# A change to a kernel

A Trainium2 kernel in raw Bass. Each change is traced through the code before it is run; then its result is given, and at the end why.

## The inputs

From the reference program:

~~~python
D_MODEL = 1024
BATCH = 1
SEQ = 256
DEPTH = 1
HEAD_DIM = 64
MIX_WIDTH = D_MODEL
WIDTH_A = MIX_WIDTH // 2
WIDTH_B = MIX_WIDTH - WIDTH_A
N_HEADS_A = WIDTH_A // HEAD_DIM
DIFF_V_DIM = 2 * HEAD_DIM
N_HEADS_B = WIDTH_B // DIFF_V_DIM
DILATED_PATTERNS = ((128, 1), (512, 4), (2048, 16))
D_FF = 2816
CONV_WIDTH = 3
NUM_BUCKETS = 32
MAX_DISTANCE = 2048
N_BIAS_HEADS = N_HEADS_A + N_HEADS_B
Q_BLOCK = 128
EPS = 1e-6
NEG = -1e30
PROJ_WIDTH = 3 * WIDTH_A + 2 * N_HEADS_B * 2 * HEAD_DIM + WIDTH_B
CTX_LEN = 256
GRID_W = 64
MIX_WIDTH_2 = D_MODEL
HY_WIDTH = MIX_WIDTH_2 // 2
HG_WIDTH = MIX_WIDTH_2 - HY_WIDTH
HG_HEADS = 4
HG_HEAD_DIM = HG_WIDTH // HG_HEADS
HY_ORDER = 2
HY_SHORT = 3
HY_BANDS = 16
HY_POS_DIM = 2 * HY_BANDS + 1
HY_FILTER_HIDDEN = 64
HY_DECAY_TARGET = 1e-2
HY_FAST_DECAY = 0.3
HY_SLOW_DECAY = 1.5
HY_WINDOW_SHIFT = 0.05
CHUNK = 64
N_EXPERTS = 16
CAPACITY_FACTOR = 2
EXPERT_FF = 2 * D_MODEL
IN_COLS = 3 * HY_WIDTH + 5 * HG_WIDTH
def setup_inputs(seed=0):
    out = dict(first_inputs(seed))
    for name, value in second_inputs(seed + 1).items():
        if name != "x":
            out[name + "_2"] = value
    return out
def setup_inputs(seed=0):
    import zlib
    import numpy as np
    out = dict(_drawn_inputs(seed))
    spreads = {}
    factors = {'norm1_g': 3.06,
     'q_norm_a': 7.298,
     'k_norm_a': 8.0,
     'q_norm_b': 6.647,
     'k_norm_b': 6.339,
     'lambda_k1': 7.873,
     'lambda_q2': 8.0,
     'lambda_k2': 8.0,
     'conv_b': 4.768,
     'ctx_2': 8.0,
     'c_ctx_2': 8.0,
     'ada_b_2': 3.243,
     'norm1_g_2': 3.586,
     'hy_conv_b_2': 8.0,
     'hy_freq1_2': 8.0,
     'hy_freq2_2': 8.0,
     'hy_norm_g_2': 6.25,
     'hg_lb_2': 8.0,
     'hg_norm_g_2': 8.0,
     'norm2_g_2': 6.467}
    for name, (base, spread) in spreads.items():
        noise = np.random.default_rng([zlib.crc32(name.encode()), seed]).standard_normal(out[name].shape)
        drawn = base * np.exp(spread * noise) if base else spread * noise
        out[name] = __import__('jax').numpy.asarray(drawn.astype(out[name].dtype))
    for name, factor in factors.items():
        out[name] = (out[name] * factor).astype(out[name].dtype)
    return out
~~~

## The kernel

This version passes the check below. Parts that the changes do not touch are left out, as marked.

~~~python
from contextlib import ExitStack
import numpy as np
import concourse.bass as bass
from concourse import mybir
F32 = mybir.dt.float32
U32 = mybir.dt.uint32
ACT = mybir.ActivationFunctionType
ALU = mybir.AluOpType
AX = mybir.AxisListType
P = 128
D = 1024
T = 256
TT = T // P
KT = D // P
# ... lines 15 to 33 left out
SQ_ID, SQ_ONE, SQ_BLK, SQ_COL, NSQ = 0, P, 2 * P, 3 * P, 3 * P + CAP
A_C, A_CCTX, A_BADA, A_G1, A_G2, A_QA, A_KA, A_QB, A_KB, A_SUB, A_C2, NA = 0, 8, 16, 64, 72, 80, 81, 82, 83, 84, 85, 93
B_ADA, B_G1, B_G2, B_HB, B_HW, B_HN, B_GN, B_B1, B_F1, B_B2, B_F2, B_LB, NB = 0, 48, 56, 64, 76, 112, 116, 117, 118, 119, 120, 121, 137
C_B, C_W0, NC_ = 0, 44, 88
D_W1, D_W2, ND = 0, 44, 88
O_A, O_B, O_SEL, NCOLS = 0, NA, NA + NB, NA + NB + 25
NCONV = NC_ + ND
WIN2 = (0, 1, 2, 3, 6, 7, 10, 11, 12, 13, 4, 5, 14, 15, 8, 9)
HY_U, Q_U, F_U, G_U, I_U = (0, 1, 2, 3, 4, 5), (6, 7), (10, 11, 12, 13), (14, 15), (8, 9)
CTX_U = F_U + I_U
NCTX = 12
GRAM_BANK = (2, 2, 2, 0, 2, 0, 2, 0, 2)
NG = len(GRAM_BANK)
NORM2_FILL = (0, 1, 2, 3, 4, 5)
# ... lines 48 to 53 stand in the diff
    "lambda": ("lam_dot", "lam_exp", "lam_row", "lam_done"),
    "hyena_norm": ("hy_inv", "hy_rstd", "y_normed", "y_turned", "hyena_done"),
    "gate_bound": ("lb_diff", "lb_exp"),
    "hgrn_norm": ("hgrn_done", "o_sq", "o_inv", "o_rstd", "o_normed", "o_turned", "hgrn_ready"),
    "router": ("logits_part", "logits_copied", "logits_done", "row_inv", "row_rstd"),
    "routing": ("router_arg", "router_exp", "affinities", "aff_turned", "places", "places_turned", "first_hot", "places_kept"),
    "final_norm": ("final_inv0", "final_rstd0", "final_inv1", "final_rstd1"),
    "ctx_norm": ("ctx_sq", "ctx_part", "ctx_sum", "ctx_inv", "ctx_rstd"),
    "filter": ("filt_windowed", "filt_abs", "filt_ready"),
}
NORMS = ("n1", "n2", "n3")
AGAIN = {"up_inputs": ("HF_done", 8), "up_sums": ("filt_summed", 2), "up_sum3": ("qk_rstd", 2), "heads_spread": ("w3_done", 8),
         "up_first": ("qk_sum", 2), "up_second": ("w3_done", 10), "up_third": ("scores_done", 16),
         "up_top": ("qk_inv", 2), "up_right": ("max_ready", 16), "up_corner": ("qk_ready", 8),
# ... lines 68 to 74 stand in the diff
        u += [("ada2", m) for m in WUP_FILL.get(i, ())]
    for i in range(FT // 2):
        u += [("wdn", i)]
        u += [("cin", CTX_U[CTX_FILL[i]])] if i in CTX_FILL else []
    u += [("ada2", m) for m in NORM3_FILL]
    u += [("win2", i) for i in WIN2]
    u += [("wout2", i) for i in range(4)]
    return u
def accumulators():
    j = [("xT", "dve")] * 4
    j += [("sin1", "dve"), ("sin2", "dve")] + [("w3", "dve")] * 4
    for i in range(12):
        j.append(("win", "act"))
# ... lines 88 to 98 left out
def constants():
    f = np.float32
    r, c = np.arange(P)[:, None], np.arange(P)[None, :]
    sq0 = np.concatenate([r == c, np.ones((P, P)), r // HD == c // HD, 1 + c[:, 0:CAP] + 0 * r], axis=1).astype(f)
# ... lines 103 to 131 left out
    win = (np.exp(-tl * deltas[None, :]) + f(0.05)).astype(f)
    sel = (np.arange(P)[:, None] == 32 * (np.arange(8) // 2)[None, :] + (np.arange(8) % 2)[None, :]).astype(f)
    sel = np.concatenate([sel, (np.arange(P)[:, None] % 32 == np.arange(NE + 1)[None, :]).astype(f)], axis=1)
    return {"k_sel": sel, "k_sq0": sq0, "k_sq": sq.transpose(1, 0, 2), "k_oh": oh, "k_cnt": cnt.astype(f),
            "k_dft": dft, "k_z": z.T, "k_win": win.reshape(P, TT, C)}
# ... lines 137 to 169 left out
def two_blocks_kernel(nc, a, out):
# ... lines 171 to 184 left out
    unit_jobs = {"win", "wout", "wup", "win2", "wout2", "wdn"}
    ctx = ExitStack()
    with ctx:
        def sb(name, shape, dt=F32):
            return ctx.enter_context(nc.sbuf_tensor(name, shape, dt))
        class Sems(dict):
            def __missing__(self, name):
                if name in CHAIN_OF:
                    return self[CHAIN_OF[name]]
                if name in AGAIN:
                    return self[AGAIN[name][0]]
                self[name] = ctx.enter_context(nc.semaphore(name))
                return self[name]
        S = Sems()
# ... lines 199 to 204 left out
        more = sb("more", [P, 4096])
        colC, colD = more[:, 0:NC_], more[:, NC_:NCONV]
# ... lines 207 to 224 left out
        ident, ones, blk = sq0[:, SQ_ID:SQ_ID + P], sq0[:, SQ_ONE:SQ_ONE + P], sq0[:, SQ_BLK:SQ_BLK + P]
# ... lines 226 to 230 left out
        dftE, t12, ohw = at(88, 2, TT, P), at(92, 512), at(94, 512)
        sinew, relw = at(64, T + 3 * 64), at(66, 12)
        zw, w1w, w2w = sinew[0:33, 0:T], sinew[0:33, T:T + 64], sinew[0:64, T + 64:T + 192]
        lamw = HR[:, 0, 0, 0:4 * HD].rearrange("p (a b) -> p a b", a=4)
        skipw = HR[:, 1, :, :]
        habs = at(32, TT, 4, C)
        qk, vnat = at(0, 8, 2, T), at(52, TT, D)
        sS, sE, sC = at(24, 2, 2, T), at(28, 2, 2, T), at(32, 2, 2, T)
        pT, oT = at(38, 2, 4, P), at(42, KT, T)
        sqq, rq = at(68, 2, 512), at(72, 2, 512)
        sqh = [at(kb, 512) for kb in (68, 70, 72, 74, 64, 66, 48, 50)]
# ... lines 242 to 247 stand in the diff
        aT, tconv = at(60, FT, T), at(0, 2, 4, T)
        masks, dft, unat = at(0, NL, P), at(16, 4, TT, P), at(24, TT, 3 * C)
        Y, y1, y2, znat, tcv = at(36, 2, TT, C), at(44, TT, C), at(48, TT, C), at(52, TT, C), at(56, 2, 2, T)
        qT, gateT, fT, U, vx, ksum = at(60, HG, T), at(64, HG, T), at(68, 2, HG, T), at(76, 2, TT, C), at(92, TT, C), at(88, HG, T)
        fC, uC, kC, vC = at(24, 2, HG, T), at(32, 2, HG, T), at(44, 2, TT, C), at(52, TT, C)
        uA, uB, Sst, AT = [at(4, HG, T), at(20, HG, T)], at(8, HG, T), at(84, 2, HG, P), at(76, TT, HG, T)
        vT = hc.rearrange("p (d h) t -> p d h t", d=2)
        ynat, ysq, osq, onat, yTg = at(88, TT, C), at(68, TT, C), at(68, TT, C), at(72, TT, C), at(88, HG, T)
        xsq, x2 = at(80, KT, T), hn.rearrange("p k t -> p (k t)").rearrange("p (t d) -> p t d", t=TT)
        Hf, If = side[:, 3 * T:3 * T + 4 * C], side[:, 3 * T + 4 * C:3 * T + 8 * C]
        EARLY = (side[:, 0:1024], side[:, 3 * T + 3 * C:3 * T + 5 * C])
# ... lines 259 to 284 left out
        MODROWS = [("ada", i) for i in range(24)] + [("ada2", i) for i in range(24)]
        def mod_rows(g):
            if g == 0:
                return X[:, 1, :], HI[:, 1, 0, :]
            return (L[:, 2, :], modrA) if g < 3 else (X[:, 1, :], modrB)
        csil = small[:, 0:8]
# ... lines 291 to 314 left out
        def again(eng, name, n):
            eng.wait_ge(S[name], AGAIN[name][1] + n)
# ... lines 317 to 336 left out
        PAIR = (more[:, :], at(32, 4096), at(48, 4096), two_slots(4), at(16, 4096), at(0, 4096), two_slots(6), at(64, 4096), two_slots(0), two_slots(2),
# ... lines 338 to 344 left out
        def pair_landed(eng, g):
            eng.wait_ge(S[f"pair{g % NPAIR}_landed"], 16 * (g // NPAIR + 1))
        def paired_rows(v, k):
            return v[:, 256 * (k // 2):256 * (k // 2) + 256].rearrange("p (m x) -> p x m", x=2)[:, k % 2, :]
        def landed(eng, n):
            eng.wait_ge(S[f"slot{n % RING}_landed"], 16 * (n // RING + 1))
# ... lines 351 to 358 left out
        UNIT_SRC = {"ada": "w_ada", "ada2": "ada_w_2", "win": "w_in", "wout": "w_out", "wup": "w_up",
# ... lines 360 to 365 left out
        def _(sp):
# ... lines 367 to 369 left out
            def expert_pair(g):
                e, q = g // NQ, g % NQ
                w, j = (w13[q % 2], q // 2) if q < NP13 else (w2, q - NP13)
                if g < LASTG:
                    sp.dma_start(PAIR[g % NPAIR], w[e, j, :, :]).then_inc(S[f"pair{g % NPAIR}_landed"], 16)
                    return
                sp.dma_start(mslot(g, 0), w[e, j, :, 0:2048]).then_inc(S[f"pair{g % NPAIR}_landed"], 16)
                for c in range(2):
                    sp.dma_start(mslot(g, 1)[:, c * D:c * D + D], w[e, j, :, 2048 + c * D:2048 + c * D + D]).then_inc(S[f"last_half{c}_landed"], 16)
            sp.dma_start(xnat[:, :, :], a["x"].rearrange("b (t p) d -> p (b t) d", p=P)).then_inc(S["x_landed"], 16)
            for n, (kind, i) in enumerate(units):
# ... lines 381 to 385 left out
                elif kind in ("ada", "ada2"):
# ... lines 387 to 392 left out
                sp.dma_start(dst, src).then_inc(S[f"slot{n % RING}_landed"], 16)
# ... lines 394 to 426 left out
            sp.dma_start(mslot(NPAIR, 1), w13[0][1, 0, :, 2048:4096]).then_inc(S[f"pair{NPAIR % NPAIR}_landed"], 16)
# ... lines 428 to 433 left out
                for n in range(2):
                    sp.wait_ge(S["out_ready"], 2 * t + n + 1)
                    sp.dma_start(out[0, t * P:t * P + P, n * 512:n * 512 + 512], outw[:, t, n * 512:n * 512 + 512]).then_inc(S["out_stored"], 16)
            sp.wait_ge(S["out_stored"], 32 * TT)
        @block.gpsimd
        def _(pool):
            def load(dst, src, name):
                pool.dma_start(dst, src).then_inc(S[name], 16)
            load(relw[0:32, :], a["rel_bias"], "small_landed")
            load(ohw[0:32, :], a["k_oh"], "small_landed")
            for i, name in enumerate(("lambda_q1", "lambda_k1", "lambda_q2", "lambda_k2")):
# ... lines 445 to 458 stand in the diff
            nc.gpsimd.tensor_copy(cond2.rearrange("p k (r c) -> p k r c", c=2), csil2.unsqueeze(2).broadcast_to([P, KT, 16, 2])
                                  ).then_inc(S["cond_repeated"], 1)
            pool.wait_ge(S["scores_done"], 16)
            def ada_load(j):
# ... lines 463 to 469 stand in the diff
                w, v = upsum[n % 3], lambda m, k: up_weights(n, m, k)
                up_landed(pool, n)
                if n >= 3:
                    again(pool, "up_second", n - 2)
                G(w[:, 0, :, :], v(1, 0), v(1, 1), ALU.add).then_inc(S["up_sums"], 1)
                again(pool, "up_sums", 3 * n + 1)
                G(w[:, 1, :, :], w[:, 0, :, :], v(0, 0), ALU.subtract).then_inc(S["up_sums"], 1)
# ... lines 477 to 482 stand in the diff
                if n == 1:
                    again(pool, "up_inputs", 2)
# ... lines 485 to 491 stand in the diff
            pool.wait_ge(S["Y_ready"], 2)
            pool.wait_ge(S["second_mods"], 3)
            pool.wait_ge(S["last_gain"], 1)
            pool.dma_start(rw[:, :, :], a["p_router"]).then_inc(S["router_landed"], 16)
            for dst, src in ((gainP, gainH), (shiftP, shiftH)):
                for hh in range(2):
                    for x in range(2):
                        pool.dma_start(dst[64 * hh:64 * hh + 64, 4 * x:4 * x + 4], src[x:P:2, 4 * hh:4 * hh + 4]).then_inc(S["pairs_dealt"], 16)
            nc.gpsimd.memset(rowcol, 0.0).then_inc(S["row_column"], 1)
            pool.wait_ge(S["row_column"], 1)
            nc.gpsimd.memset(rowcol[:, NE:NE + 1], 1.0).then_inc(S["row_column"], 1)
# ... lines 503 to 511 left out
                                        aff[:, :, e].unsqueeze(3).broadcast_to([P, TT, 4, CAP]), ALU.mult).then_inc(S["gates_spread"], 1)
            reached(pool, "places_kept")
            gates_of(slice(0, 1))
            with pool.Fori(0, NE - 1) as i:
                pool.wait_ge(S["gates_turned"], i + 1)
                pool.wait_ge(S["places_spread"], i + 1)
                gates_of(bass.ds(i + 1, 1))
        @block.scalar
        def _(act):
            A = nc.scalar.activation
            def load(dst, src, name):
                act.dma_start(dst, src).then_inc(S[name], 16)
# ... lines 524 to 530 stand in the diff
                for i in range(4):
                    out_of_bank(act, last_job, i)
                    A(hn[:, 2 * i:2 * i + 2, :], hT[:, 2 * i:2 * i + 2, :], ACT.Square).then_inc(S["norm_squares"], 1)
            act.wait_ge(S["cols_landed"], 16)
            A(csil, colA[:, A_C:A_C + 8], ACT.Silu)
            A(csil2[:, :, 0], colA[:, A_C2:A_C2 + 8], ACT.Silu)
# ... lines 537 to 544 stand in the diff
                    act.wait_ge(S["mod_cols_done"], g)
                src, dst = mod_rows(g)
                A(dst, src, ACT.Copy).then_inc(S["mod_rows_copied"], 1)
            def sine(i):
                act.wait_ge(S["sin_arg"], i + 1)
                A(sint[0:64 * i + 64, 2 * i + 1, :], sint[0:64 * i + 64, 2 * i, :], ACT.Sin).then_inc(S["sin_out"], 1)
            sine(0)
            act.wait_ge(S["norm_inverse"], 1)
            A(rs[:, 2, :], rs[:, 1, :], ACT.Sqrt).then_inc(S["norm_root"], 1)
            sine(1)
            copy_mod_rows(0)
            for k in range(KT):
# ... lines 557 to 571 left out
            def raw(i, u):
                j = pos["win"][i]
                act.wait_ge(S["unit_done"], upos[("win", i)] + 1)
# ... lines 575 to 585 left out
            for i in range(12):
                if i == 5:
                    root(0)
                if i == 11:
                    root(1)
                    A(idle, ones[:, 0:1], ACT.Exp)
# ... lines 592 to 610 left out
            def context_squares(i):
                act.wait_ge(S["unit_done"], upos[("win", 11)] + 1)
# ... lines 613 to 617 left out
            for p in range(NP_ + 2):
# ... lines 619 to 629 left out
                        e.then_inc(S["exp_ready"], 1)
                if 1 <= p <= NP_:
                    q = p - 1
                    b = q % 2
                    act.wait_ge(S["inv_ready"], q + 1)
                    for i in range(2 if q < 8 else 1):
                        last = A(sC[:, b, i, :], sC[:, b, i, :], ACT.Copy, scale=rz[:, 2 * b + i:2 * b + i + 1])
                    last.then_inc(S["probs_scaled"], 1)
                if p >= 2:
                    q = p - 2
                    act.wait_ge(S["probs_turned"], q + 1)
                    if q >= 2:
# ... lines 642 to 649 stand in the diff
            for g in range(2):
                A(sqq[:, g, :], oT[:, 4 + 2 * g:6 + 2 * g, :].rearrange("p a b -> p (a b)"), ACT.Square).then_inc(S["sub_sq"], 1)
            for g in range(2):
                act.wait_ge(S["sub_inv"], g + 1)
                A(rq[:, g, :], rq[:, g, :], ACT.Sqrt).then_inc(S["sub_rstd"], 1)
            reached(act, "ctx_inv")
            A(rsc[:, :], rs[:, 1, :], ACT.Sqrt).then_inc(S["ctx_rstd"], 1)
            def norm_act(tag, last_job, shift):
                squares(last_job)
                act.wait_ge(S["norm_inverse"], NORMS.index(tag) + 1)
                A(rs[:, 2, :], rs[:, 1, :], ACT.Sqrt).then_inc(S["norm_root"], 1)
                for k in range(KT):
# ... lines 662 to 668 stand in the diff
                    again(act, "up_corner", n - 2)
                A(upkept[n % 3], L[:, pos["wup"][n] % 4, T:2 * T], ACT.Copy).then_inc(S["up_copied"], 1)
            def first_taps(n):
                i, g = UPS[n]
                j = pos["wup"][n]
                act.wait_ge(S["unit_done"], upos[("wup", i + g * (FT // 2))] + 1)
                if n >= 4:
                    act.wait_ge(S["ffn_act"], i - 1)
                for m in range(2):
                    c = 2 * (i + g * (FT // 2)) + m
                    A(tconv[:, i % 2, 2 * g + m, :], L[:, j % 4, m * T:m * T + T], ACT.Identity,
                      bias=colC[:, C_B + c:C_B + c + 1], scale=colD[:, D_W1 + c:D_W1 + c + 1]).then_inc(S["tap1"], 1)
            for s_ in range(NUP + 3):
                if s_ >= 3:
                    first_taps(s_ - 3)
                if s_ == 7:
                    copy_mod_rows(3)
# ... lines 686 to 703 left out
            for c in range(6):
                if c == 3:
                    copy_mod_rows(4)
# ... lines 707 to 721 left out
            copy_mod_rows(5)
# ... lines 723 to 790 left out
            A(idle, ones[:, 0:1], ACT.Sqrt)
# ... lines 792 to 796 left out
            A(idle, ones[:, 0:1], ACT.Exp)
# ... lines 798 to 817 left out
            A(idle, ones[:, 0:1], ACT.Sqrt)
# ... lines 819 to 826 left out
        def _(dve):
# ... lines 828 to 833 left out
            def done(ins, name):
                ins.then_inc(S[name], 1)
            dve.wait_ge(S["cols_landed"], 16)
            dve.wait_ge(S["cond_ready"], 1)
            done(V.tensor_copy(cond1a, csil.unsqueeze(2).broadcast_to([P, KT, 32])), "cond_repeated")
# ... lines 839 to 841 left out
            def sine_arg(i):
                b, f, nm = ((B_B1, B_F1, "sin1"), (B_B2, B_F2, "sin2"))[i]
                dve.wait_ge(S[nm + "_done"], 1)
                n = 64 * i + 64
                arg, kk = sint[0:n, 2 * i, :], rs[0:n, 1, :]
                done(V.tensor_scalar(arg, L[0:n, pos[nm][0] % 4, 0:T], colB[0:n, b:b + 1], colB[0:n, f:f + 1],
                                     ALU.add, ALU.mult), "lin_emptied_by_dve")
                out_of_bank(dve, nm)
                if i == 1:
                    dve.wait_ge(S["norm_root"], 1)
                link(V.tensor_scalar(kk, arg, 1.0 / TWO_PI, ROUND, ALU.mult, ALU.add))
                link(V.tensor_scalar(kk, kk, -ROUND, None, ALU.add))
                for part in (PI2_A, PI2_B, PI2_C):
# ... lines 855 to 861 stand in the diff
                    done(V.tensor_tensor(hf[:, t, q, :], L[:, pos["w3"][n] % 4, :], winw[:, t, :], ALU.mult), "lin_emptied_by_dve")
                if n0 == 4:
                    out_of_bank(dve, "w3", 7)
                    for o in range(2):
                        last = V.memset(hf[0:1, 0, 2 * o + 1, :], 0.0)
                    done(last, "filt_windowed")
                    reached(dve, "filt_windowed")
            sine_arg(0)
            V.tensor_scalar(qgain[:, 0:1], colA[:, A_QA:A_QA + 1], HD ** -0.5, None, ALU.mult)
            V.tensor_copy(qgain[:, 1:2], colA[:, A_KA:A_KA + 1])
            V.tensor_scalar(qgain[:, 2:3], colA[:, A_QB:A_QB + 1], HD ** -0.5, None, ALU.mult)
# ... lines 873 to 925 left out
                    V.tensor_tensor(h[:, o, 0, :], bank, h[:, o, 1, :], ALU.add)
                    e_, o_ = (bank, h[:, o, 1, :]) if i == 0 else (h[:, o, 1, :], bank)
                    done(V.tensor_tensor(h[:, o, 1, :], e_, o_, ALU.subtract), "lin_emptied_by_dve")
            def head_inverse(n):
                dve.wait_ge(S["qk_sum"], n + 1)
                dve.wait_ge(S["qk_raw"], 4 * n + 4)
                link(V.tensor_scalar(hinv[n], X[:, 0, :], 1.0 / HD, EPS, ALU.mult, ALU.add))
                done(V.reciprocal(hinv[n], hinv[n]), "qk_inv")
            def head_scales(n):
                again(dve, "heads_spread", n + 1)
                for u in range(4 * n, 4 * n + 4):
# ... lines 937 to 942 stand in the diff
            for i in range(2):
                last = V.tensor_tensor_reduce(lamw[0:1, 2 * i, :], lamw[0:1, 2 * i, :], lamw[0:1, 2 * i + 1, :], 1.0, 0.0,
                                              ALU.mult, ALU.add, lamr[:, i:i + 1])
            done(last, "lam_dot")
# ... lines 947 to 952 stand in the diff
            reached(dve, "lb_exp")
            link(V.tensor_tensor(lbc, bnd[:, 0:8], bnd[:, 8:16], ALU.add))
            link(V.reciprocal(lbc, lbc))
            link(V.tensor_tensor(lbc, bnd[:, 0:8], lbc, ALU.mult))
# ... lines 957 to 972 stand in the diff
            def pair_max(p):
                isb, b, t = p >= 8, p % 2, (p % 8) % 2
                x = (p % 8) // 2
                dve.wait_ge(S["scores_done"], p + 1)
                w0 = P * (1 - t)
                if p >= 2:
                    dve.wait_ge(S["exp_ready"], 2 * p - 2)
                for i in range(2):
                    h = NHA + x if isb else 2 * x + i
                    last = V.tensor_tensor_reduce(sS[:, b, i, :], X[:, 2 * b + i, 0:T], biasW[:, h, w0:w0 + T], 1.0, -3e38,
                                                  ALU.add, ALU.max, mx[:, 2 * b + i:2 * b + i + 1])
# ... lines 984 to 1072 left out
                                                      ALU.mult, ALU.add)
                    done(last, "lin_emptied_by_dve")
                    norm_partial(kind, i)
                out_of_bank(dve, kind, 3)
            residual("wout", lambda k: mod1[:, 16 + k:17 + k])
            def norm_dve(tag, g):
                dve.wait_ge(S["norm_sum"], NORMS.index(tag) + 1)
                link(V.tensor_scalar(rs[:, 0, :], X[:, 0, 0:T], 1.0 / D, EPS, ALU.mult, ALU.add))
                done(V.reciprocal(rs[:, 1, :], rs[:, 0, :]), "norm_inverse")
                dve.wait_ge(S["norm_root"], NORMS.index(tag) + 1)
                for k in range(KT):
                    done(V.scalar_tensor_tensor(hn[:, k, :], hT[:, k, :], gain[:, g, k:k + 1], rs[:, 2, :], ALU.mult, ALU.mult), "norm_scaled")
# ... lines 1085 to 1095 stand in the diff
                else:
                    done(V.scalar_tensor_tensor(asum, awide[j % 3], c_, asum, ALU.mult, ALU.add), "ada_summed")
            def up_inputs():
                B = lambda k, t: hn[:, 4 * k:4 * k + 4, t * P:t * P + P]
                dve.wait_ge(S["norm_ready"], KT + 4)
                done(V.tensor_tensor(upin[:, 0, :, :], B(0, 1), B(0, 0), ALU.subtract), "up_inputs")
                dve.wait_ge(S["norm_ready"], 2 * KT)
                again(dve, "up_inputs", 1)
                done(V.tensor_tensor(upin[:, 1, :, :], B(1, 1), upin[:, 0, :, :], ALU.subtract), "up_inputs")
                done(V.tensor_tensor(upin[:, 2, :, :], B(1, 1), B(0, 1), ALU.subtract), "up_inputs")
                again(dve, "up_inputs", 2)
                done(V.tensor_tensor(upin[:, 3, :, :], B(1, 0), upin[:, 1, :, :], ALU.subtract), "up_inputs")
# ... lines 1108 to 1114 left out
            def up_top(n):
                again(dve, "up_copied", n + 1)
                done(V.tensor_tensor(up_bank(n, 0, 0), up_bank(n, 0, 0), upkept[n % 3][:, 0:P], ALU.add), "up_top")
            def up_right(n):
                again(dve, "up_second", n + 1)
                v = uppart[:, (n % 2) * P:(n % 2) * P + P]
                link(V.tensor_tensor(v, up_bank(n, 1, 0), upkept[n % 3][:, P:T], ALU.add))
                done(V.tensor_tensor(up_bank(n, 0, 1), up_bank(n, 0, 1), v, ALU.add), "up_right")
            def up_corner(n):
                again(dve, "up_third", n + 1)
                done(V.tensor_tensor(up_bank(n, 1, 1), up_bank(n, 1, 0), upkept[n % 3][:, P:T], ALU.add), "up_corner")
            def taps(n):
# ... lines 1127 to 1132 stand in the diff
                    u_ = L[:, j % 4, m * T:m * T + T]
                    last = V.scalar_tensor_tensor(o_[:, 1:T], u_[:, 0:T - 1], colC[:, C_W0 + c:C_W0 + c + 1], o_[:, 1:T], ALU.mult, ALU.add)
                link(last)
                for m in range(2):
                    c = 2 * (i + g * (FT // 2)) + m
                    o_ = tconv[:, i % 2, 2 * g + m, :]
                    u_ = L[:, j % 4, m * T:m * T + T]
                    last = V.scalar_tensor_tensor(o_[:, 0:T - 1], u_[:, 1:T], colD[:, D_W2 + c:D_W2 + c + 1], o_[:, 0:T - 1], ALU.mult, ALU.add)
                done(last, "lin_emptied_by_dve")
            def gated(i):
                dve.wait_ge(S["gate_silu"], i + 1)
                done(V.tensor_tensor(aT[:, 2 * i:2 * i + 2, :], tconv[:, i % 2, 2:4, :], tconv[:, i % 2, 0:2, :], ALU.mult), "ffn_act")
# ... lines 1145 to 1164 left out
            for j in range(len(SUMMED)):
# ... lines 1166 to 1352 left out
            link(V.tensor_tensor_scan(run, ones[0:NE, 0:1].broadcast_to([NE, T]), sel, 0.0, ALU.mult, ALU.add))
# ... lines 1354 to 1406 left out
        def _(pe):
# ... lines 1408 to 1428 left out
            def sum_squares():
                for k in range(KT):
                    if k % 2 == 0:
                        pe.wait_ge(S["norm_squares"], k // 2 + 1)
                    last = MM(X[:, 0, 0:T], ones, hn[:, k, :], start=(k == 0), stop=(k == KT - 1))
                last.then_inc(S["norm_sum"], 1)
            def sum_partial(n):
                pe.wait_ge(S["norm_partial"], n)
                pe.wait_ge(S["norm_squares"], 4 * n + 4)
                for k in (0, KT - 2, KT - 1):
                    last = MM(X[:, 0, 0:T], ones, hn[:, k, :], start=(k == 0), stop=(k == KT - 1))
                last.then_inc(S["norm_sum"], 1)
            def normed(n):
                waited = []
                def tile(k):
                    if k not in waited:
                        waited.append(k)
                        pe.wait_ge(S["norm_ready"], n * KT + k + 1)
                    return hn[:, k, :]
                return tile
            def mod_products(m):
# ... lines 1450 to 1456 stand in the diff
                cond = (cond1a if g == 0 else cond1b if g < 3 else cond2)[:, k, :]
                for c in range(4):
                    last = MM(mod_rows(g)[0][32 * c:32 * c + 32, :], cond, slot(n)[:, c * 512:c * 512 + 512],
# ... lines 1460 to 1470 stand in the diff
                if g == 2:
                    pe.wait_ge(S["mods_ready"], 1)
                if g >= 4:
                    pe.wait_ge(S["second_mods"], g - 3)
                for h in range(4):
                    last = nc.tensor.transpose(mod_turned(g)[:, h * P:h * P + P], mod_rows(g)[1][:, h * P:h * P + P], ident)
# ... lines 1477 to 1483 stand in the diff
                    MM(aux("w3", n), parity(sint[h0:h0 + 64, 3, :], t), w3w[h0:h0 + 64, q % 2, :], start=True, stop=True).then_inc(S["w3_done"], 1)
            def filter_sums():
                pe.wait_ge(S["filt_summed"], 2)
                for o in range(2):
                    bank = aux("l1", o)
                    MM(bank, ones, habs[:, 1, o, :], start=True, stop=True).then_inc(S["l1_done"], 1)
            def filter_spectra(o):
                reached(pe, "filt_ready")
                pe.wait_ge(S["dftE_landed"], 16)
                for i in range(4):
                    MM(aux("HF", 4 * o + i), dftE[:, i // 2, i % 2, :], hsd[:, o, i % 2, i // 2, :], start=True, stop=True).then_inc(S["HF_done"], 1)
# ... lines 1495 to 1514 left out
            def sum_heads(n):
                pe.wait_ge(S["lin_emptied_by_act"], emptied[pos["win"][3 if n == 0 else 9]][1])
# ... lines 1517 to 1519 left out
                for q in range(4):
                    last = MM(X[32 * q:32 * q + 32, 0, :], two, sqh[4 * n + q], start=True, stop=True, skip_group_check=True)
# ... lines 1522 to 1529 left out
            mod_products(0)
            pe.wait_ge(S["sin_out"], 1)
            MM(aux("sin2")[:, 0:T], w2w, sint[0:64, 1, :], start=True, stop=True).then_inc(S["sin2_done"], 1)
            for m in range(1, 8):
                mod_products(m)
# ... lines 1535 to 1540 left out
            for i in range(12):
                if i in (4, 5, 10, 11):
                    tokens("win", i, pos["win"][i], hn, 0)
# ... lines 1544 to 1547 left out
                    tokens("win", i, pos["win"][i], hn, 1)
                else:
                    features("win", i, pos["win"][i], h1)
# ... lines 1551 to 1560 left out
                if i == 3:
                    reached(pe, "lam_row")
                    MM(aux("lam")[:, 0:1], ones[0:1, :], lamr[:, 1:2], start=True, stop=True).then_inc(S["lam_done"], 1)
# ... lines 1564 to 1584 left out
            def pv(p):
# ... lines 1586 to 1588 left out
                    pe.wait_ge(S["o_copied"], p)
                if isb:
                    for kt in range(TT):
                        last = MM(PVB, vnat[:, kt, C + x * P:C + x * P + P], pT[:, b, kt, :], start=(kt == 0), stop=(kt == 1), skip_group_check=True)
                else:
                    for i in range(2):
                        for kt in range(TT):
                            last = MM(PVB[HD * i:HD * i + HD, :], vnat[:, kt, (2 * x + i) * HD:(2 * x + i) * HD + HD], pT[:, b, 2 * i + kt, :],
                                      start=(kt == 0), stop=(kt == 1), skip_group_check=True)
                last.then_inc(S["pv_done"], 1)
            pe.wait_ge(S["qk_ready"], 8)
# ... lines 1600 to 1612 stand in the diff
                    mod_columns(1)
                if p >= 1:
                    pv(p - 1)
                if p == 15:
                    mod_columns(2)
            def norm_sums():
                for g in range(2):
                    pe.wait_ge(S["sub_sq"], g + 1)
                    MM(X[:, g, :], ones, sqq[:, g, :], start=True, stop=True).then_inc(S["sub_sum"], 1)
                reached(pe, "ctx_part")
                MM(X[:, 2, 0:T], ones, rs[:, 0, :], start=True, stop=True).then_inc(S["ctx_sum"], 1)
            pe.wait_ge(S["probs_copied"], 16)
            pe.wait_ge(S["o_copied"], 16)
            pe.wait_ge(S["mods_ready"], 2)
            for ks in (range(4), range(4, KT)):
                for i in range(4):
# ... lines 1629 to 1632 left out
                    for m in range(2):
                        for k in ks:
                            if i == 0 and m == 0 and k in (4, 6):
                                pe.wait_ge(S["sub_ready"], (k - 2) // 2)
                            last = MM(L[:, j % 4, m * T:m * T + T], w[:, k, m * P:m * P + P], oT[:, k, :],
                                      start=(k == 0 and m == 0), stop=(k == KT - 1), skip_group_check=True)
# ... lines 1639 to 1642 left out
            for m in NORM2_FILL[:2]:
                mod_products(24 + m)
            sum_partial(1)
            for m in NORM2_FILL[2:]:
                mod_products(24 + m)
            h2 = normed(1)
            def up_product(out, w, x, first=False):
                for k in range(4):
                    last = MM(out, w[:, k, :], x(k), start=(first and k == 0), stop=True, skip_group_check=True)
# ... lines 1652 to 1698 left out
            for s_ in range(NUP + 2):
# ... lines 1700 to 1719 left out
                if s_ in (3, 5):
                    mod_products(24 + WUP_FILL[(s_ - 3) // 2][0])
# ... lines 1722 to 1737 left out
            def down(i, kk, m):
                w = slot(upos[("wdn", i)]).rearrange("p (k n) -> p k n", k=2)
                return MM(L[:, pos["wdn"][m // 2] % 4, (m % 2) * T:(m % 2) * T + T], w[:, kk, m * P:m * P + P], aT[:, 2 * i + kk, :],
                          start=(i == 0 and kk == 0 and m % 2 == 0), stop=(i == FT // 2 - 1 and kk == 1), skip_group_check=True)
            for i in range(FT // 2 - 2):
# ... lines 1743 to 1750 left out
                if i == 3:
                    mod_fold(4)
# ... lines 1753 to 1773 left out
            mod_fold(5)
            for m in NORM3_FILL:
                mod_products(24 + m)
# ... lines 1777 to 1892 left out
            def wout2_part(i, ks):
# ... lines 1894 to 1897 left out
                for m in range(2):
                    for k in ks:
                        last = MM(L[:, j % 4, m * T:m * T + T], w[:, k, m * P:m * P + P], yTh[:, k, :] if k < HG else yTg[:, k - HG, :],
                                  start=(k == 0 and m == 0), stop=(k == KT - 1), skip_group_check=True)
# ... lines 1902 to 1913 left out
            def router_part(i):
                out_of_bank(pe, "wout2", i)
                def quarter(g, w, v):
                    return MM(X[32 * g:32 * g + 32, 1, 0:T], w, v, start=(i == 0), stop=(i == 3), skip_group_check=True)
# ... lines 1918 to 1924 left out
            def token_major(n):
                lin_free(pe, pos["xnat"][n])
                out_of_bank(pe, "wout2", 2 * (n % 2) + 1)
                for q in range(4):
                    t, k = n // 2, 4 * (n % 2) + q
                    last = MM(XB[n][:, q * P:q * P + P], hT[:, k, t * P:t * P + P], ident, start=(q == 0), stop=True, skip_group_check=True)
# ... lines 1931 to 1933 left out
            MM(BIASB, ones, bsb, start=True, stop=True).then_inc(S["bias_done"], 1)
# ... lines 1935 to 1953 left out
            for part in range(2):
                pe.wait_ge(S["ranked"], 1 + 2 * part)
                for k in range(4 * part, 4 * part + 4):
                    h0 = HD * (k // 4)
                    last = MM(X[h0:h0 + HD, 2, (k % 4) * P:(k % 4) * P + P], ones[:, 0:HD], dg[:, k, :], start=True, stop=True)
# ... lines 1959 to 1964 left out
            def expert_pick(e):
                for t in range(TT):
                    for q in range(4):
                        last = MM(PICKB[CAP * q:CAP * q + CAP, :], ohx[:, t, :], x2[:, t, T * q:T * q + T], start=(t == 0), stop=(t == TT - 1),
                                  skip_group_check=True)
# ... lines 1970 to 1998 left out
            def expert_down(e, g0):
# ... lines 2000 to 2004 left out
                for u in range(16, EU):
# ... lines 2006 to 2009 left out
                    for c in range(2):
                        if g == LASTG and x == 1:
                            pe.wait_ge(S[f"last_half{c}_landed"], 16)
# ... lines 2013 to 2020 left out
            def expert_scatter(e):
                pe.wait_ge(S["expert_gates"], e + 1)
                pe.wait_ge(S["expert_y"], e + 1)
                for t in range(TT):
                    for n in range(2):
                        h0 = HD * n
                        MM(XB[2 * t + n], ge[h0:h0 + HD, t, :], ys[h0:h0 + HD, :], start=False, stop=True, skip_group_check=True
# ... lines 2028 to 2041 left out
INPUTS = ["x", "c", "w_ada", "b_ada", "norm1_g", "w_in", "q_norm_a", "k_norm_a", "q_norm_b", "k_norm_b", "rel_bias",
# ... lines 2043 to 2047 left out
def kernel(**inputs):
# ... lines 2049 to 2057 left out
    laid = [("p_cols", cols), ("p_conv", conv), ("p_router", router_rows(inputs["router_w_2"])), ("p_sine", sine), ("p_third", third),
# ... lines 2059 to 2069 left out
~~~

## The check

Each version is built for the chip and then run in the instruction-level simulator with its race detector on. The run must end, and the outputs must be finite and agree with the reference within bounds. A version can fail by a data race, a semaphore race, a deadlock, NaN or inf, wrong values, a read of memory that it has not written, or a refusal by the build. The simulator fills memory that was never written with NaN and refuses most reads of bytes that still belong to an earlier tile. The race detector takes semaphore waits and drains, with what follows from them, as order. Queue order serves between TensorE's matmuls and transposes, except in the row-tile case below; on another engine it does not order a compute instruction's write after an earlier compute instruction's read, whatever the distance. It also counts as data races, when nothing orders them, two engines on one PSUM bank and 32-partition quadrant, reads included; two matmuls from different row tiles of one tiling mode into one bank and quadrant; and two Pool instructions in which different Q7 cores both read or both write the same 16 partitions, the cores being counted from each operand's start partition. A wait on an engine's compute instruction covers its earlier compute instructions. Most reads of SBUF or PSUM bytes last written under another tensor's name are refused, padding included.

## Change 1, to the kernel above

~~~diff
--- before.py
+++ after.py
@@ -48,6 +48,9 @@
 WUP_FILL = {0: (6,), 1: (7,)}
 SUMMED = (8, 9, 10, 11, 12, 13, 14, 15, 16, 17, 18, 19, 20, 21, 22)
 WDN_SUMMED = 2
+FIRST_SUMMED = (8, 9, 10, 11, 12, 13, 14, 15)
+NFS = len(FIRST_SUMMED)
+ATT_FILL = {1: 16, 3: 17, 5: 18, 7: 19, 9: 20, 11: 21, 12: 22, 13: 23}
 CTX_FILL = {1: 1, 2: 2, 3: 3, 5: 4, 6: 5}
 NORM3_FILL = (23,)
 CHAINS = {
@@ -68,7 +71,7 @@
          "up_copied": ("qk_raw", 8), "ada2_landed": ("counts_landed", 16)}
 CHAIN_OF = {step: chain for chain, steps in CHAINS.items() for step in steps}
 def units_of():
-    u = [("ada", i) for i in range(8)] + [("win", i) for i in range(12)] + [("ada", i) for i in range(8, 24)]
+    u = [("ada", i) for i in range(8)] + [("win", i) for i in range(12)] + [("ada", i) for i in range(16, 24)]
     u += [("wout", i) for i in range(4)] + [("ada2", m) for m in NORM2_FILL]
     for i in range(FT // 2):
         u += [("wup", i)] + ([("cin", CTX_U[0])] if i == FT // 2 - 1 else []) + [("wup", FT // 2 + i)]
@@ -242,6 +245,7 @@
         hinv = (at(76, 512), at(16, 512))
         each, eachc = at(18, P), at(18.5, 2)
         modrA, modrB = at(60, 512), at(40, 512)
+        awide1, asum1 = more[:, 0:2048], more[:, 2048:4096]
         awide, asum = (at(8, 2048), at(16, 2048), at(0, 2048)), at(82, 2048)
         cond1a, cond1b, cond2 = HI[:, 1, 1, 0:256].rearrange("p (k r) -> p k r", k=KT), at(94, KT, 32), at(92, KT, 32)
         rsc = at(95, T)
@@ -445,14 +449,25 @@
                 load(lamw[0:1, i, :], a[name], "small_landed")
             load(skipw[0:1, :, :], a["hy_bias_2"], "small_landed")
             pool.wait_ge(S["slot7_landed"], 16)
+            def first_load(j):
+                if j:
+                    pool.wait_ge(S["ada_summed"], j)
+                q, k = FIRST_SUMMED[j] // KT, FIRST_SUMMED[j] % KT
+                load(awide1, a["w_ada"][0, k * P:k * P + P, 2048 * q:2048 * q + 2048], "ada0_landed")
+            first_load(0)
             load(hc[:, :, :], a["p_ctx"], "ctx_landed")
             load(dftE[:, :, :, :], a["k_dft"][:, 0:2, :, :], "dftE_landed")
             load(cntW[:, :], a["k_cnt"], "counts_landed")
+            first_load(1)
             reached(pool, "filt_abs")
             G = nc.gpsimd.tensor_tensor
             G(habs[:, 0, :, :], habs[:, 0, :, :], habs[:, 1, :, :], ALU.add).then_inc(S["filt_summed"], 1)
             pool.wait_ge(S["filt_summed"], 1)
             G(habs[:, 1, 0:2, :], habs[:, 0, 0:4:2, :], habs[:, 0, 1:4:2, :], ALU.add).then_inc(S["filt_summed"], 1)
+            for j in range(2, NFS):
+                first_load(j)
+            pool.wait_ge(S["ada_summed"], NFS)
+            load(more[:, 0:NCONV], a["p_conv"], "ada1_landed")
             pool.wait_ge(S["rel_stored"], 16)
             pool.wait_ge(S["cond_ready"], 1)
             nc.gpsimd.tensor_copy(cond1b, csil.unsqueeze(2).broadcast_to([P, KT, 32])).then_inc(S["cond_repeated"], 1)
@@ -463,7 +478,7 @@
                 if j == 2:
                     pool.wait_ge(S["ffn_act"], FT // 2)
                 if j >= 3:
-                    pool.wait_ge(S["ada_summed"], j - 2)
+                    pool.wait_ge(S["ada_summed"], NFS + j - 2)
                 q, k = SUMMED[j] // KT, SUMMED[j] % KT
                 pool.dma_start(awide[j % 3], a["ada_w_2"][0, k * P:k * P + P, 2048 * q:2048 * q + 2048]).then_inc(S[f"ada{j % 3}_landed"], 16)
             def up_sums(n):
@@ -477,6 +492,7 @@
                 again(pool, "up_sums", 3 * n + 2)
                 G(w[:, 3, :, :], v(0, 1), w[:, 1, :, :], ALU.subtract).then_inc(S["up_sums"], 1)
             ada_load(0)
+            pool.wait_ge(S["ada1_landed"], 16)
             ada_load(1)
             pool.wait_ge(S["o_copied"], 16)
             for n in range(NUP):
@@ -485,7 +501,7 @@
                 up_sums(n)
             for j in range(2, len(SUMMED)):
                 ada_load(j)
-            pool.wait_ge(S["ada_summed"], len(SUMMED))
+            pool.wait_ge(S["ada_summed"], NFS + len(SUMMED))
             pool.wait_ge(S["ffn_act"], FT // 2)
             pool.dma_start(masks[:, :, :], a["k_sq"]).then_inc(S["masks_landed"], 16)
             pool.dma_start(dft[:, :, :, :], a["k_dft"]).then_inc(S["dft_landed"], 16)
@@ -524,7 +540,6 @@
             load(sq0[:, :], a["k_sq0"], "sq0_landed")
             load(cols[:, :], a["p_cols"], "cols_landed")
             load(sinew[:, :], a["p_sine"], "sine_landed")
-            load(more[:, 0:NCONV], a["p_conv"], "filter_landed")
             load(w3w[:, :, :], a["p_third"], "filter_landed")
             load(winw[:, :, :], a["k_win"], "filter_landed")
             def squares(last_job):
@@ -537,8 +552,8 @@
             A(csil2[:, :, 1], colA[:, A_CCTX:A_CCTX + 8], ACT.Silu).then_inc(S["cond_ready"], 1)
             squares("xT")
             def copy_mod_rows(g):
-                if g == 4:
-                    act.wait_ge(S["ada_folded"], 1)
+                if g in (1, 4):
+                    act.wait_ge(S["ada_folded"], 1 if g == 1 else 2)
                 else:
                     act.wait_ge(S["unit_done"], upos[MODROWS[8 * g + 7]] + 1)
                 if g >= 1:
@@ -642,8 +657,8 @@
                         act.wait_ge(S["pv_done"], q - 1)
                     n = 4 if q < 8 else 2
                     A(pT[:, q % 2, 0:n, :].rearrange("p a b -> p (a b)"), PTB[:, 0:n * P], ACT.Copy).then_inc(S["probs_copied"], 1)
-                if p in (6, 15):
-                    copy_mod_rows(1 if p == 6 else 2)
+                if p in (0, 15):
+                    copy_mod_rows(1 if p == 0 else 2)
                 if 10 <= p < 14:
                     context_squares(p - 10)
             act.wait_ge(S["o_copied"], 16)
@@ -662,7 +677,7 @@
                     act.wait_ge(S["norm_scaled"], NORMS.index(tag) * KT + k + 1)
                     A(hn[:, k, :], hn[:, k, :], ACT.Identity, bias=shift(k)).then_inc(S["norm_ready"], 1)
             norm_act("n2", "wout", lambda k: mod1[:, 24 + k:25 + k])
-            act.wait_ge(S["filter_landed"], 48)
+            act.wait_ge(S["ada1_landed"], 16)
             def up_copied(n):
                 again(act, "up_first", n + 1)
                 if n >= 3:
@@ -855,7 +870,7 @@
                     link(V.scalar_tensor_tensor(arg, kk, -part, arg, ALU.mult, ALU.add))
                 done(V.tensor_scalar(arg, arg, PI_F32, -PI_F32, ALU.min, ALU.max), "sin_arg")
             def window(n0):
-                dve.wait_ge(S["filter_landed"], 48)
+                dve.wait_ge(S["filter_landed"], 32)
                 for n in range(n0, n0 + 4):
                     t, q = n // 4, n % 4
                     dve.wait_ge(S["w3_done"], n + 1)
@@ -937,6 +952,14 @@
                     g = (u // 2) % 4
                     v = qk[:, u, :, :].rearrange("p m t -> p (m t)")
                     done(V.scalar_tensor_tensor(v, v, qgain[:, g:g + 1], X[:, u % 4, :], ALU.mult, ALU.mult), "qk_ready")
+            def first_sum(j):
+                dve.wait_ge(S["ada0_landed"], 16 * (j + 1))
+                if j == 0:
+                    dve.wait_ge(S["cond_ready"], 1)
+                    done(V.tensor_scalar(asum1, awide1, csil[:, 0:1], None, ALU.mult), "ada_summed")
+                else:
+                    dve.wait_ge(S["ada_summed"], j)
+                    done(V.scalar_tensor_tensor(asum1, awide1, csil[:, j:j + 1], asum1, ALU.mult, ALU.add), "ada_summed")
             dve.wait_ge(S["rel_done"], 1)
             done(V.tensor_copy(t12[0:12, :], L[0:12, pos["rel"][0] % 4, :]), "lin_emptied_by_dve")
             dve.wait_ge(S["small_landed"], 16 * 7)
@@ -947,6 +970,7 @@
             link(V.tensor_tensor(lbc, bnd[:, 0:8], bnd[:, 8:16], ALU.max))
             V.tensor_tensor(bnd[:, 0:8], bnd[:, 0:8], lbc, ALU.subtract)
             done(V.tensor_tensor(bnd[:, 8:16], bnd[:, 8:16], lbc, ALU.subtract), "lb_diff")
+            first_sum(0)
             reached(dve, "lam_exp")
             link(V.tensor_tensor(lamr[:, 0:1], lamr[:, 2:3], lamr[:, 3:4], ALU.subtract))
             done(V.tensor_scalar(lamr[:, 1:2], lamr[:, 0:1], LAMBDA_INIT, -1.0, ALU.add, ALU.mult), "lam_row")
@@ -957,16 +981,23 @@
             link(V.tensor_scalar(omc, lbc, -1.0, 1.0, ALU.mult, ALU.add))
             V.tensor_scalar(ksc, omc, P ** -0.5, None, ALU.mult)
             done(V.tensor_scalar(nksc, omc, -(P ** -0.5), None, ALU.mult), "bounds_ready")
+            first_sum(1)
             invert_sums()
             reached(dve, "lam_done")
             done(V.tensor_copy(neglam, L[:, pos["lam"][0] % 4, 0:1]), "lin_emptied_by_dve")
+            first_sum(2)
             normalise_filters()
             link(V.tensor_reduce(eachc, ident.rearrange("p (q h c) -> p h q c", q=4, h=2)[:, :, :, 0], AX.X, ALU.add))
             link(V.tensor_copy(each.rearrange("p (h c) -> p h c", h=2), eachc.unsqueeze(2).broadcast_to([P, 2, HD])))
+            first_sum(3)
             head_inverse(0)
+            first_sum(4)
             head_scales(0)
             filter_halves(0)
+            first_sum(5)
             filter_halves(1)
+            first_sum(6)
+            first_sum(7)
             head_inverse(1)
             unmask_bias()
             head_scales(1)
@@ -1085,11 +1116,11 @@
             norm_dve("n2", 1)
             def ada_sum(j):
                 k = SUMMED[j] % KT
-                dve.wait_ge(S[f"ada{j % 3}_landed"], 16 * (j // 3 + 1) + (AGAIN["ada2_landed"][1] if j % 3 == 2 else 0))
+                dve.wait_ge(S[f"ada{j % 3}_landed"], 16 * (j // 3 + 1) + (16 * NFS, 16, AGAIN["ada2_landed"][1])[j % 3])
                 if j:
-                    dve.wait_ge(S["ada_summed"], j)
+                    dve.wait_ge(S["ada_summed"], NFS + j)
                 if k == 0 and j:
-                    dve.wait_ge(S["ada_folded"], 1)
+                    dve.wait_ge(S["ada_folded"], 2)
                 c_ = csil2[:, k, 0:1]
                 if k == 0:
                     done(V.tensor_scalar(asum, awide[j % 3], c_, None, ALU.mult), "ada_summed")
@@ -1127,6 +1158,8 @@
                 i, g = UPS[n]
                 j = pos["wup"][n]
                 dve.wait_ge(S["tap1"], 2 * n + 2)
+                if n == 0:
+                    dve.wait_ge(S["ada1_landed"], 16)
                 for m in range(2):
                     c = 2 * (i + g * (FT // 2)) + m
                     o_ = tconv[:, i % 2, 2 * g + m, :]
@@ -1450,7 +1483,7 @@
                 g, k = m // KT, m % KT
                 n = upos[MODROWS[m]]
                 landed(pe, n)
-                if m in (0, 8):
+                if m in (0, 16):
                     pe.wait_ge(S["cond_repeated"], 1 if m == 0 else 3)
                 if k == 0 and g >= 1:
                     pe.wait_ge(S["mod_rows_copied"], g)
@@ -1460,11 +1493,11 @@
                               start=(k == 0), stop=(k == KT - 1), skip_group_check=True)
                 last.then_inc(S["unit_done"], 1)
             def mod_fold(g):
-                pe.wait_ge(S["ada_summed"], KT if g == 4 else len(SUMMED))
+                pe.wait_ge(S["ada_summed"], {1: NFS, 4: NFS + KT, 5: NFS + len(SUMMED)}[g])
                 pe.wait_ge(S["mod_rows_copied"], g)
                 for c in range(4):
-                    last = MM(mod_rows(g)[0][32 * c:32 * c + 32, :], ones[:, 0:32], asum[:, c * 512:c * 512 + 512],
-                              start=True, stop=(g == 4), skip_group_check=True)
+                    last = MM(mod_rows(g)[0][32 * c:32 * c + 32, :], ones[:, 0:32], (asum1 if g == 1 else asum)[:, c * 512:c * 512 + 512],
+                              start=True, stop=(g != 5), skip_group_check=True)
                 last.then_inc(S["ada_folded"], 1)
             def mod_columns(g):
                 pe.wait_ge(S["mod_rows_copied"], g + 1)
@@ -1477,7 +1510,7 @@
                 last.then_inc(S["mod_cols_done"], 1)
             def third_layer(n0, count):
                 pe.wait_ge(S["sin_out"], 2)
-                pe.wait_ge(S["filter_landed"], 48)
+                pe.wait_ge(S["filter_landed"], 32)
                 for n in range(n0, n0 + count):
                     t, q = n // 4, n % 4
                     h0 = 64 * (q // 2)
@@ -1600,13 +1633,12 @@
             scores(0)
             scores(1)
             pe.wait_ge(S["lin_emptied_by_act"], emptied[pos["win"][11]][1])
-            mod_products(8)
-            mod_products(9)
+            mod_fold(1)
             for p in range(17):
                 if p + 2 < 16:
                     scores(p + 2)
-                if p < 14:
-                    mod_products(10 + p)
+                if p in ATT_FILL:
+                    mod_products(ATT_FILL[p])
                 if p < 16:
                     turn_probs(p)
                 if p == 8:
~~~

### Trace

**Step 1. The hunks.**
- Constants: `FIRST_SUMMED` = 8..15, `NFS` = 8, `ATT_FILL` maps eight values of `p` to products 16..23.
- `units_of`: ring units ada 8..15 go.
- `awide1`, `asum1`: `more[:, 0:2048]` and `more[:, 2048:4096]`.
- Pool: eight `first_load`s on `ada0_landed`; the conv load moves here on `ada1_landed`; later `ada_summed` waits gain `NFS`; a wait precedes `ada_load(1)`.
- ACT: the conv load goes; `copy_mod_rows(1)` follows `ada_folded` 1 and moves from p=6 to p=0; the tap wait becomes `ada1_landed` 16.
- DVE: `first_sum(0..7)` are interleaved; thresholds shift; `taps(0)` gains a wait; `filter_landed` 48 becomes 32.
- PE: `mod_fold(1)` replaces products 8..15, in bank `L[:, 2, :]`; `cond_repeated` 3 moves to m=16.

**Step 2. Is the sum the same mathematics?** For j=0..7, `FIRST_SUMMED[j]` = 8..15 gives q=1, k=j. The load takes rows 128j..128j+127 and columns 2048..4095 of `w_ada`, which is group g=1. `first_sum(j)` multiplies by `csil[:, j:j+1]` and adds. `mod_fold` multiplies by `ones[:, 0:32]`, summing 128 partitions into 32 equal rows for each 512-column piece, the row layout of the removed products. The first sum writes all 2048 columns of `asum1`, so nothing unwritten is accumulated. The values agree up to rounding.

**Step 3. Operands.** `scalar_tensor_tensor(asum1, awide1, csil[:, j:j+1], asum1, ...)` takes two SBUF tensors starting in the same quadrant plus a [P,1] fp32 scalar, the form of the existing `ada_sum`. The Trainium skill's VectorE page warns that a same-engine read after write is not safe without a semaphore; `dve.wait_ge(S["ada_summed"], j)` supplies it. `csil` comes from ACT, and `cond_ready` follows both later Silu instructions, covering it.

**Step 4. Can a load overwrite `awide1` while it is read?** `first_load(0)` has no earlier user in the printed lines, because ACT's conv load is deleted. `first_load(1)` waits for `ada_summed` 1, `first_load(4)` for 4 and `first_load(7)` for 7; each value means the previous sum is finished. The conv load into columns 0..175 waits for 8, after the last read of `awide1`, and leaves `asum1` alone. These waits order every reuse.

**Step 5. DMA semaphores.** The DMA page of the Trainium skill warns that two in-flight DMAs on one semaphore can satisfy a wait early. On `ada0_landed`, load j+1 is issued only after sum j, which waited for 16(j+1), so one is in flight. The total is 128. Later `ada_sum(0)` waits 16+128=144, and `ada_sum(3)` waits 32+128=160. On `ada1_landed` the conv load brings 16; pool waits for it before `ada_load(1)`; `ada_sum(1)` waits 32 and `ada_sum(4)` 48. The third stream keeps its counts offset of 16. None is met by a wrong increment.

**Step 6. Is there a cycle between pool and DVE?** Pool stops at `first_load(1)` until `first_sum(0)`. That needs `rel_done`, `small_landed` 112 and the first load, all issued by pool earlier where pool is the source. dftE, ctx and counts loads also precede the stop. `filt_summed` now comes after `first_sum(0)`; DVE's own consumer, `invert_sums`, comes after `first_sum(1)`. For `first_sum(1)` load 1 is issued before pool waits for `filt_abs`. Loads 2..7 follow `filt_summed` and have no other waits except sums 1..6. A cycle would need PE to run `filter_sums` ahead of the product that raises `rel_done`; those PE calls are left out. DVE drains rel before l1, which points the other way, but the PE order is not shown.

**Step 7. Does PE reach `mod_fold(1)`?** It waits for `ada_summed` 8. Sum 7 lies before `head_inverse(1)` and `head_scales(1)` on DVE, while PE has already waited `qk_ready` 8 before scores. Thus the sums are complete by then. `mod_rows_copied` 1 is group 0. For bank L2, the win-11 ACT wait remains, and `ada_summed` 8 follows both `filter_halves` drains on DVE.

**Step 8. ACT at p=0.** `copy_mod_rows(1)` waits `ada_folded` 1 (issued by PE before its loop) and `mod_cols_done` 1, as before. PE p=0 does `scores(2)` and `turn_probs(0)`. PE p=1 product 16 waits `mod_rows_copied` 2, supplied at ACT's p=0, so L2 is read before group 2 overwrites it. Is `modrA` free this early? It is 60..62 KiB: `vnat` ends at 60, `sinew` begins at 64, `oT` ends at 50. `ada_folded` 1 also follows the filter work on DVE and PE. Unprinted views at that place cannot be checked.

**Step 9. Rest of the attention loop.** Products 16..23 run at p=1,3,5,7,9,11,12,13, in unit order and before wout. `mod_columns(1)` at p=8 finds count 2. ACT p=15 waits product 23 and `mod_cols_done` 2. PE p=15 then turns group 2. `cond_repeated` 3 at m=16 needs pool's two copies, which precede its `scores_done` wait.

**Step 10. Does the ring shift?** Eight units fewer: wout moves from 36 to 28. `slot7_landed` and `two_slots(6)` indicate eight slots, so every later unit keeps its slot; waits go through `upos`. Any unprinted `upos` lookup of ada 8..15 is not visible.

**Step 11. Conv readers.** ACT waits `ada1_landed` 16 before `first_taps`; DVE waits at `taps(0)`, before any colC or colD read. The two remaining filter loads total 32, matching both printed waits.

**Step 12. Fold counts.** `mod_fold(1)` raises `ada_folded` to 1 and `mod_fold(4)` to 2. ACT g=4 and DVE's k=0 with j>0 both wait 2. PE waits 16 for g=4 and 23 for g=5. `stop=(g != 5)` is True for 1 and 4 and False for 5, where product 23 completes the group.

**Step 13. Weighing.** No certain fault was found. The riskiest new access is the repeated DMA into `awide1`; `pool.wait_ge(S["ada_summed"], j)` closes it. What remains is the unseen PE place of `filter_sums` and unseen users of `more`. The forecast is that the version passes.

Verdict before the run: it passes the check (chance of passing: 83 in 100).

### Result

The version passed the check.

## Why change 1 passed

A near version failed with a semaphore race:

~~~text
SemaphoreRace: Activation (I-1236) waits for semaphore $149 ada1_landed >= 16, which can be met by Pool (I-681) (incremented it to 16) and also by Pool (I-688) (incremented it to 32): on hardware the wait may pass after either.
~~~

From that version to this one:

~~~diff
--- before.py
+++ after.py
@@ -493,4 +493,5 @@
                 G(w[:, 3, :, :], v(0, 1), w[:, 1, :, :], ALU.subtract).then_inc(S["up_sums"], 1)
             ada_load(0)
+            pool.wait_ge(S["ada1_landed"], 16)
             ada_load(1)
             pool.wait_ge(S["o_copied"], 16)
~~~

The easiest place to break is `ada1_landed`, which now serves the convolution load as well as the five `ada_load`s with `j % 3 == 1`. `load(more[:, 0:NCONV], a["p_conv"], "ada1_landed")` brings it to 16, and `ada_load(1)` brings it to 32. ACT's `act.wait_ge(S["ada1_landed"], 16)` and DVE's wait in `taps` must mean that the convolution columns have landed.

In the near version Pool issued both DMAs with waits on other semaphores between them, none of which follows the conv load. The message says the Activation wait for 16 "can be met by Pool (I-681)" and by "Pool (I-688)". Likely I-681 is the conv load and I-688 is `ada_load(1)`.

The added `pool.wait_ge(S["ada1_landed"], 16)` stands directly before `ada_load(1)`, so only the conv load can supply the first 16. `ada_sum(1)` then needs 32. The message gives the rule that a wait must not be meetable by different increments. The Trainium skill's DMA page gives the hardware ground: two DMAs in flight on one semaphore let a wait pass before the earlier data has landed. A chip run of the near version is not run.

`ada0_landed` needs no such line: each later load follows an `ada_summed` wait, and that sum waited for the previous load.

The trace in hindsight. The forecast was right. Step 5 decided it: it names the two-in-flight hazard, finds the 16 from the conv load, and cites Pool's wait before `ada_load(1)`. Its counts recompute: 8 × 16 = 128, then 144, 160, 32 and 48.

Step 13 ranks the `awide1` reloads as riskiest, while the near version shows `ada1_landed` to be the place that broke.

Steps 6 and 8 rested partly on left-out lines, and step 10 inferred eight ring slots because `RING` is not printed. The pass settles their doubts for the simulator's check: no cycle around `filter_sums`, no conflict at `modrA`, no fault from other users of `more` or from the shifted ring.

To carry over. When a DMA is moved onto a semaphore that a later DMA also increments, check that the issuing queue waits for the first one's full count, or for something that itself waited for it, before it issues the second. Otherwise a consumer's wait for the first count can be met by either.
